# A change to a kernel

A Trainium2 kernel in raw Bass. Each change is traced through the code before it is run; then its result is given, and at the end why.

## The inputs

From the reference program:

~~~python
D_MODEL = 2048
BATCH = 1
SEQ = 256
DEPTH = 1
HEAD_DIM = 128
GRID_W = 64
Q_BLOCK = 128
EPS = 1e-6
A_HEADS = D_MODEL // (2 * HEAD_DIM)
A_KV_HEADS = A_HEADS // 4
A_GROUP = A_HEADS // A_KV_HEADS
A_ROPE_THETA = 10000.0
AXIAL_DIM = HEAD_DIM // 2
B_VDIM = 2 * HEAD_DIM
B_HEADS = D_MODEL // (2 * B_VDIM)
PARTIAL_ROPE_DIM = HEAD_DIM // 4
PARTIAL_ROPE_THETA = 500000.0
A_Q = A_HEADS * HEAD_DIM
A_KV = A_KV_HEADS * HEAD_DIM
B_QK = B_HEADS * 2 * HEAD_DIM
B_V = B_HEADS * B_VDIM
D_IN = A_Q + 2 * A_KV + 2 * B_QK + B_V
D_MIX = A_Q + B_V
D_FF = 5632
DEPTH_2 = 2
CTX_LEN = 256
POOL_WIDTH = D_MODEL // 4
CONV_WIDTH = D_MODEL // 4
NA_WIDTH = D_MODEL - POOL_WIDTH - CONV_WIDTH
MIX_WIDTH = POOL_WIDTH + NA_WIDTH + CONV_WIDTH
POOL_WINDOWS = (2, 4, 8, 16)
POOL_GROUP = POOL_WIDTH // len(POOL_WINDOWS)
NA_HEAD_DIM = 64
NA_HEADS = NA_WIDTH // NA_HEAD_DIM
NA_KH = 8
NA_KW = 16
ROPE_THETA = 10000.0
CONV_K = 31
NORM_EPS = 1e-6
LN_EPS = 1e-5
OFF_A_V = 0
def setup_inputs(seed=0):
    out = dict(first_inputs(seed))
    for name, value in second_inputs(seed + 1).items():
        if name != "x":
            out[name + "_2"] = value
    return out
def setup_inputs(seed=0):
    import zlib
    import numpy as np
    out = dict(_drawn_inputs(seed))
    spreads = {}
    factors = {'ffn1_norm': 5.081,
     'mix_norm': 3.025,
     'a_q_norm': 8.0,
     'a_k_norm': 8.0,
     'b_q_norm': 4.934,
     'b_k_norm': 4.578,
     'b_subln': 5.887,
     'ffn2_norm': 8.0,
     'out_norm': 2.875,
     'ctx_2': 2.794,
     'b_mod_2': 8.0,
     'norm_g_2': 8.0,
     'pool_scale_2': 4.243,
     'na_rpb_2': 24.703,
     'conv_dw_b_2': 57.762,
     'conv_ln_g_2': 42.021,
     'conv_ln_b_2': 64.0,
     'conv_pw_b_2': 60.247,
     'final_norm_g_2': 21.201}
    for name, (base, spread) in spreads.items():
        noise = np.random.default_rng([zlib.crc32(name.encode()), seed]).standard_normal(out[name].shape)
        drawn = base * np.exp(spread * noise) if base else spread * noise
        out[name] = __import__('jax').numpy.asarray(drawn.astype(out[name].dtype))
    for name, factor in factors.items():
        out[name] = (out[name] * factor).astype(out[name].dtype)
    return out
~~~

## The kernel

This version passes the check below. Parts that the changes do not touch are left out, as marked.

~~~python
from contextlib import ExitStack
import numpy as np
import concourse.bass as bass
from concourse import mybir
F32 = mybir.dt.float32
F32R = mybir.dt.float32r
ACT = mybir.ActivationFunctionType
ALU = mybir.AluOpType
AX = mybir.AxisListType.X
P = 128
D = 2048
KT = D // P
L = 256
CH = 512
# ... lines 15 to 19 left out
A_HEADS, B_HEADS = 8, 4
# ... lines 21 to 23 left out
GRID = 64
NB = 192
# ... lines 26 to 32 left out
LOOK = 2
RING = 4
# ... lines 35 to 63 left out
def bias_rows(rpb):
# ... lines 65 to 69 left out
    first = np.clip(q_col - 8, 0, GRID - 16)
# ... lines 71 to 77 left out
        self.pieces, self.taken, self.groups, self.fulls, self.turns = pieces, taken, groups, fulls, turns
def build(nc, a, out, xs_dram, gate_rows):
    ctx = ExitStack()
    with ctx:
        sem_names = """raw0 raw1 raw2 raw3 hi_made lo_made pieces_used acc_done acc_taken tp_done tg_full tg_hi
# ... lines 83 to 89 left out
        S = {n: ctx.enter_context(nc.semaphore(n)) for n in sem_names}
        base = (nc.sbuf_base + 63) // 64 * 64
        top = [base]
        def at(name, offset, shape, dt=F32):
            top[0] = max(top[0], base + offset + 4 * int(np.prod(shape[1:])))
            return nc.alloc_sbuf_tensor_at(name, shape, dt, offset=base + offset)
        K1 = 1024
# ... lines 97 to 99 left out
        H = 32 * K1
        Q = 96 * K1
# ... lines 102 to 137 left out
        qkvg = at("qkvg", Q, [P, 4, 4, 2 * CH])
# ... lines 139 to 148 left out
        ya = at("ya", Q + 83 * K1, [P, 4, CH])
        gC = at("gC", Q + 91 * K1, [P, 4, CH])
        rot = at("rot", Q + 99 * K1, [P, 2, 2, L])
# ... lines 152 to 158 stand in the diff
        sT = at("sT", Q + 64 * K1, [P, 4, CH])
        cpw = at("cpw", Q + 73 * K1, [P, 4, CH])
        cpb = at("cpb", Q + 99 * K1, [P, CH])
        ball = at("ball", H + 39 * K1, [P, NA_H * 6 * GRID + L])
# ... lines 163 to 169 left out
        ident = keep("ident", [P, P])
# ... lines 171 to 190 left out
        mx = keep("mx", [P, 2, 2])
# ... lines 192 to 203 left out
        acc = [ctx.enter_context(nc.psum_tensor(f"acc{i}", [P, CH], F32)) for i in range(4)]
        tp = [ctx.enter_context(nc.psum_tensor(f"tp{i}", [P, CH], F32)) for i in range(2)]
        cgw = ctx.enter_context(nc.psum_tensor("cgw", [P, 2, CH], F32))
        cg = [cgw[:, i, :] for i in range(2)]
        phases = {}
        total = [0, 0, 0, 0, 0]
        def phase(name, pieces, taken, groups, fulls=0, turns=None):
# ... lines 211 to 231 left out
        for ly in range(2):
# ... lines 233 to 244 left out
        TG = ((1, 0, 0, 0), (1, 1, 2, 1), (0, 0, 8, 0), (2, 0, 4, 1), (2, 1, 6, 0), (3, 0, 18, 1), (3, 1, 20, 0),
# ... lines 246 to 277 left out
            m, q = divmod(g, 4)
            return 2 * m + q % 2, q // 2
        def kt_of(n):
# ... lines 281 to 287 stand in the diff
            return acc[e] if g % 2 == 0 else cg[e]
        def side_bank(ly, t):
            return (cg[0], cg[1], tp[0], tp[1])[t] if ly == 0 else tp[t]
# ... lines 291 to 296 left out
        def piece_of(ly, first, t):
            return first + (2 if ly else 1) * t
# ... lines 299 to 304 left out
        O_TURNED = (0, 1, 2, 3, 12, 13, 14, 15)
# ... lines 306 to 318 left out
        def first_bank(nt, c):
            return 2 * (c % 2) if nt == 2 else 0
# ... lines 321 to 325 left out
        def raw_piece(g):
            u, half = spot(g)
            return raw[:, u % RING, half * CH:(half + 1) * CH]
        def hi_piece(act, g):
            u, half = spot(g)
# ... lines 331 to 345 left out
        def chunk_pieces(pe, src, nt, p0, kts, bank, free, after=None, before=None, apart=False, between=None):
# ... lines 347 to 351 left out
            def low_product(j, t):
                last = mm_low(pe, bank[t][:], src(0, kt_of(j), t), (p0 + j) % RING, j == kts - 1)
                if j == kts - 1 and t < nt - 1:
                    last.then_inc(S["acc_done"], 1)
                if t == nt - 1:
                    last.then_inc(S["pieces_used"], 1)
# ... lines 358 to 390 left out
        def bank_done(eng, ph, nt, c, t, kts=16):
            if t < nt - 1:
                eng.wait_ge(S["acc_done"], ph.done + (nt - 1) * c + t + 1)
            else:
                eng.wait_ge(S["pieces_used"], ph.pieces + kts * (c + 1))
# ... lines 396 to 409 left out
        def pair_cols(lap, u, off, width):
            first = lap * P + (u * P + off)
            return slice(first, first + width)
        def na_groups(step, nt):
            for g in range(1, 8 * len(kinds_of(nt)) // 2 + 1):
                step(g)
# ... lines 416 to 430 left out
        def o_total(n):
            return B_HEADS + 8 * (3 if n > 0 else 0) + 8 * (2 if n > 1 else 0)
# ... lines 433 to 518 left out
        def _(act):
# ... lines 520 to 594 left out
            def stream(p0, chunks, kts=16, last=False, after=None):
                for c in range(chunks):
                    for j in range(LOOK, kts + (0 if last and c == chunks - 1 else LOOK)):
                        hi_piece(act, p0 + kts * c + j)
                        if after:
                            after(c, j)
# ... lines 601 to 792 left out
            units = 0
            for ly in range(2):
                nt = NT[ly]
                z_side = (ca0_side, ca1_side)[ly]
                def ca_side(c, j, ly=ly, nt=nt, z_side=z_side):
                    z_side(c, j)
                    ph = phases[f"ca{ly}"]
                    if c in (2, 4) and 5 <= j < 5 + nt:
# ... lines 801 to 804 left out
                        else:
                            act.activation(ca[:, 4, t], ca[:, 4, t], ACT.Silu).then_inc(S["ag_made"], 1)
# ... lines 807 to 814 left out
                    if (c, j) in pool_places(ly)[1]:
                        g = pool_places(ly)[1].index((c, j))
                        act.wait_ge(S["pl_done"], 4 * ly + g + 1)
                        act.activation(pdT[:, g, 0:nt * P], cg[g % 2][:, 0:nt * P], ACT.Copy).then_inc(S["pl_taken"], 1)
# ... lines 819 to 821 left out
                def gate_c(c, j, ly=ly, nt=nt):
                    if c == 0 and 5 <= j < 5 + nt:
                        act.wait_ge(S["acc_taken"], phases[f"ca{ly}"].taken + 5 * nt)
                        act.activation(gC[:, j - 5], ca[:, 2, j - 5], ACT.Silu).then_inc(S["gc_made"], 1)
# ... lines 826 to 831 left out
                def conv_silu(t, ly=ly, k0=k0):
                    act.wait_ge(S["cz_done"], k0 + t + 1)
                    for c in range(4):
                        ins = act.activation(sT[:, t, c * P:(c + 1) * P], side_bank(ly, t)[:, c * P:(c + 1) * P], ACT.Silu,
# ... lines 836 to 845 stand in the diff
                        turn_columns(2 * (p - 4))
                        turn_columns(2 * (p - 4) + 1)
                    if p == 15:
# ... lines 849 to 863 stand in the diff
                    if kinds[u % U][1] < 2:
                        act.activation(pr[:, s, 0:NK], pr[:, s, 0:NK], ACT.Exp, bias=nm4[:, s, 0:1], scale=-1.0,
                                       accum_out=sm4[:, s, 0:1]).then_inc(S["p_made"], 1)
# ... lines 867 to 872 left out
                def na_pt(u):
                    act.wait_ge(S["pt_done"], u0 + u + 1)
                    act.wait_ge(S["o_done"], 12 + v0 + max(u // 2 - 1, 0))
                    w = NK if kinds[u % U][1] < 2 else 2 * L
                    act.activation(pt[:, u % 4, 0:w], tp[u % 2][:, 0:w], ACT.Copy).then_inc(S["pt_taken"], 1)
                def step(g):
# ... lines 879 to 885 left out
                G = U // 2
# ... lines 887 to 892 left out
                def o_hi(n, ly=ly, nt=nt):
                    ph, dst = phases[f"mx{ly}"], hT[0][:, kt_of(n), 0:nt * P]
                    if n in O_TURNED:
                        k = O_TURNED.index(n)
                        act.wait_ge(S["tp_done"], ph.turns + k + 1)
                        act.activation(dst, o_bank(nt, k), ACT.Copy).then_inc(S["tg_hi"], 1)
                    else:
                        act.wait_ge(S["o_taken"], o_total(ly + 1))
# ... lines 901 to 936 left out
        def _(dve):
# ... lines 938 to 940 left out
            def group_lo(g, dst, dst_hi, src):
                dve.wait_ge(S["tg_hi"], g + 1)
                dve.tensor_tensor(dst, src, dst_hi, ALU.subtract).then_inc(S["tg_lo"], 1)
# ... lines 944 to 952 left out
            def x_lo(ph, v, c):
                for f in range(2):
                    dve.wait_ge(S["tg_hi"], ph.groups + 2 * c + f + 1)
# ... lines 956 to 960 left out
                    ins.then_inc(S["tg_lo"], 1)
# ... lines 962 to 983 left out
            def z_full(ph, src, n, streams):
                f0 = ph.fulls + later(streams)
                wait(dve, "tg_lo", ph.groups - ph.fulls + f0 + n - 1)
# ... lines 987 to 989 left out
            def z_lo(ph, n, streams):
                kt = kt_of(n)
                dve.wait_ge(S["tg_hi"], ph.groups + later(streams) + n + 1)
# ... lines 993 to 997 left out
                ins.then_inc(S["tg_lo"], 1)
# ... lines 999 to 1009 left out
            def gate_up(ph, gates, ly, extra):
# ... lines 1011 to 1014 left out
                for c in range(FC):
# ... lines 1016 to 1023 left out
                    for t in range(2):
                        dve.wait_ge(S["gate_act"], gates + 2 * c + t + 1)
# ... lines 1026 to 1034 left out
            def down_proj(ph, ly, after, apart=False):
                for c in range(4):
# ... lines 1037 to 1042 left out
                    for t in range(1 if apart and c == 3 else 0, 2):
                        down_take(ph, c, t)
            def both_chunks(ph, take, after):
                for p in range(LOOK, 32 + LOOK):
                    lo_piece(dve, ph.pieces + p)
                    c = 0 if p < 16 + LOOK else 1
                    after(c, p - 16 * c)
                    if p == 30:
                        dve.wait_ge(S["acc_done"], ph.done + 1)
                        take(0, 0)
                        dve.wait_ge(S["pieces_used"], ph.pieces + 28)
                        take(0, 1)
                dve.wait_ge(S["acc_done"], ph.done + 2)
# ... lines 1056 to 1062 stand in the diff
                        if extra:
# ... lines 1064 to 1070 stand in the diff
            dve.memset(dw[:], 0.0).then_inc(S["cols_taken"], 1)
            dve.wait_ge(S["cols_taken"], 2)
            dve.wait_ge(S["cols_made"], 1)
            dve.tensor_copy(vec[:], acc[0][:, 0:NV]).then_inc(S["cols_taken"], 1)
            for j in range(LOOK):
# ... lines 1076 to 1078 left out
            def rows_take():
                dve.wait_ge(S["cols_made"], 2)
                for dst, c0, c1 in ((bmod[:], 0, 96), (cvec[:], 96, 120), (dw[:, 0, 0:124], P, P + 124),
                                    (dw[:, 1, 0:124], 2 * P, 2 * P + 124)):
                    dve.tensor_copy(dst, tp[0][:, c0:c1]).then_inc(S["cols_taken"], 1)
# ... lines 1084 to 1198 left out
                dve.tensor_copy(ob[:, h], tp[1][:].rearrange("p (t n) -> p t n", n=L)).then_inc(S["o_taken"], 1)
# ... lines 1200 to 1289 left out
                dve.tensor_tensor(xv, acc[2 * (c % 2) + t][:], xv, ALU.add).then_inc(S["acc_taken"], 1)
# ... lines 1291 to 1377 left out
                    dve.tensor_tensor(xv, tm3[:], xv, ALU.add).then_inc(S["acc_taken"], 1)
# ... lines 1379 to 1392 left out
            units = 0
            for ly in range(2):
                nt = NT[ly]
                def ca_take(i, t, ly=ly, nt=nt):
                    if i == 0 and t == 0:
                        dve.wait_ge(S["xs_out"], XS_OUT[ly])
                    dve.tensor_copy(ca[:, CA[i][1], t], acc[first_bank(nt, i) + t][:]).then_inc(S["acc_taken"], 1)
                z_side = (ca0_side, ca1_side)[ly]
                def ca_side(c, j, ly=ly, nt=nt, z_side=z_side):
# ... lines 1402 to 1410 left out
                    if c == 4 and j in ((9, 10, 14, 15) if ly == 0 else (14, 15)):
# ... lines 1412 to 1417 left out
                        dve.tensor_tensor(ya[:, t], ya[:, t], ca[:, 4, t], ALU.mult).then_inc(S["py_taken"], 1)
# ... lines 1419 to 1423 left out
                def rope(c, j, ly=ly):
# ... lines 1425 to 1451 left out
                def conv_gate(t, ly=ly, nt=nt):
# ... lines 1453 to 1456 left out
                    if t:
                        dve.wait_ge(S["yc_made"], (4 if ly else 0) + t)
# ... lines 1459 to 1466 left out
                    ins.then_inc(S["yc_made"], 1)
                def conv_end(c, j, ly=ly, nt=nt):
# ... lines 1469 to 1481 left out
                for nm_, c0, n_, snt in SEGS[ly]:
# ... lines 1483 to 1489 left out
                    def take4(i, t, c0=c0, nm_=nm_, snt=snt):
                        if nm_ == "q":
                            dve.tensor_scalar(qk2[:, 0, 4 * i + t, 0:nt * P], turned_bank(ly, nm_, t), NA_D ** -0.5, None,
                                              ALU.mult).then_inc(S["acc_taken"], 1)
                        elif nm_ == "k":
                            dve.tensor_copy(qk2[:, 1, 4 * i + t], turned_bank(ly, nm_, t)).then_inc(S["acc_taken"], 1)
                        else:
# ... lines 1497 to 1503 stand in the diff
                G = U // 2
                def na_max(u):
                    s = u % 4
                    e, t = kinds[u % U]
                    dve.wait_ge(S["s_done"], 16 + u0 + u + 1)
                    if u == 0:
                        dve.wait_ge(S["nil_made"], ly + 1)
                    if u % (2 * U) == 0:
                        dve.wait_ge(S[f"bias_in{u // U // 2}"], 16 * (ly + 1))
                    if t < 2:
                        first = (2 * (2 * (u // U) + e) + t) * NB
                        w = ball[:, first:first + NB]
                        both = bass.AP(tensor=w.tensor, offset=w.offset, ap=[w.ap[0], [2 * NA_H * NB - first, 2], [1, NB]])
                        dve.tensor_tensor_reduce(pr[:, s, 0:NK].rearrange("p (s n) -> p s n", n=NB),
                                                 score_bank(u // 2, e)[:, 0:NK].rearrange("p (s n) -> p s n", n=NB), both, -1.0, 3e38,
                                                 ALU.add, ALU.min, nm4[:, s, 0:1]).then_inc(S["m_ready"], 1)
                    else:
                        for k in range(2):
                            cols = slice(k * L, (k + 1) * L)
                            ins = dve.tensor_tensor_reduce(pr[:, s, cols], score_bank(u // 2, e)[:, cols], nil, -1.0, 3e38, ALU.add, ALU.min,
                                                           nm4[:, s, k:k + 1])
                        ins.then_inc(S["m_ready"], 1)
                def na_gate(g):
# ... lines 1527 to 1533 stand in the diff
                    for k in range(n):
                        gv = qkvg[:, 3, t + k, g // G * P:(g // G + 1) * P].rearrange("p (e d) -> p e d", d=NA_D)
                        ins = dve.tensor_tensor(gv, gv, rr4[:, s:s + 2, k:k + 1].broadcast_to([P, 2, NA_D]), ALU.mult)
                    ins.then_inc(S["gr_made"], 1)
                def na_out(g):
                    t = kinds[2 * g % U][1]
                    n = 2 if t == 2 else 1
                    cols = slice(g % 2 * L, g % 2 * L + n * P)
                    block = qkvg[:, 3, t:t + n, g // G * P:(g // G + 1) * P]
                    dve.wait_ge(S["gt_done"], v0 + g + 1)
                    dve.tensor_copy(block, tok_tiles(acc[3][:, cols])).then_inc(S["gt_taken"], 1)
                    dve.wait_ge(S["o_done"], 12 + v0 + g + 1)
                    dve.wait_ge(S["gt_taken"], v0 + g + 1)
# ... lines 1547 to 1562 stand in the diff
                    if n in O_TURNED:
                        dve.tensor_tensor(low, o_bank(nt, O_TURNED.index(n)), high.bitcast(F32),
                                          ALU.subtract).then_inc(S["tg_lo"], 1)
# ... lines 1566 to 1573 stand in the diff
                        if i == 0:
                            dve.wait_ge(S["x4r_in"], 32 if ly == 0 else 48)
                        dve.wait_ge(S[f"gat_in{i}"], 16 * (ly + 1))
                    dve.wait_ge(S["acc_taken"], phases[f"o2{ly}"].taken + t - 1 + nt * i)
                    dve.tensor_tensor(tm2[:, t % 2], acc[first_bank(nt, i) + t][:], gatb[:, t // 2, cols], ALU.mult)\
# ... lines 1579 to 1586 left out
                        dve.tensor_tensor(xv, tm2[:, t % 2], xv, ALU.add).then_inc(S["acc_taken"], 1)
# ... lines 1588 to 1626 left out
        def _(pe):
# ... lines 1628 to 1644 left out
            def begin(ph):
                pe.wait_ge(S["tg_lo"], ph.groups)
                wait(pe, "acc_taken", ph.taken)
            def x_turn(ph, c, ready=None):
                if ready:
                    ready()
                for f in range(2):
                    wait(pe, "tg_lo", ph.groups + 2 * c + f - 1 if c else ph.groups)
# ... lines 1653 to 1656 left out
                    ins.then_inc(S["tp_done"], 1)
            def h_ready(nph, kt):
                pe.wait_ge(S["tg_lo"], nph.groups + kt // 2 + 1)
            def gate_up(ph, nph, gates, turn):
                def u_turn(c):
                    pe.wait_ge(S["acc_taken"], ph.taken + 2 * c + 2)
                    pe.wait_ge(S["cols_taken"], 7)
                    for f in range(2):
                        pe.wait_ge(S["tg_lo"], ph.groups + 2 * c + f - 1)
# ... lines 1666 to 1669 left out
                        ins.then_inc(S["tp_done"], 1)
                for c in range(FC):
                    p0 = ph.pieces + 32 * c
                    for j in range(32):
                        kt, half = spot(j)
# ... lines 1675 to 1677 left out
                        for t in range(2):
                            if kt == 0 and c == 0:
                                wait(pe, "acc_taken", ph.taken - 3 + 2 * half + t)
                            elif kt == 0 and half == 0:
                                pe.wait_ge(S["gate_act"], gates + 2 * (c - 1) + t + 1)
# ... lines 1683 to 1686 left out
                            if kt == KT - 1:
                                pe.wait_ge(S["lo_made"], p0 + j + 1)
                                last = mm_low(pe, acc[2 * half + t][:], h1[0][:, kt, t * P:(t + 1) * P],
                                              (p0 + j) % RING, True)
                                if t == 0:
                                    last.then_inc(S["acc_done"], 1)
                        if kt < KT - 1:
                            pe.wait_ge(S["lo_made"], p0 + j + 1)
                            for t in range(2):
                                last = mm_low(pe, acc[2 * half + t][:], h1[0][:, kt, t * P:(t + 1) * P],
                                              (p0 + j) % RING, False)
                        last.then_inc(S["pieces_used"], 1)
# ... lines 1699 to 1703 left out
            def down_proj(ph, gates, u_turn, after, apart=False):
                def last_rows(j):
                    pe.wait_ge(S["tg_lo"], ph.groups - (2 if kt_of(j) < FT - 4 else 0))
# ... lines 1707 to 1710 left out
                for c in range(4):
                    def free(t, c=c):
                        if c == 0:
                            pe.wait_ge(S["gate_act"], gates + 2 * FC)
# ... lines 1715 to 1719 left out
            def turned_stream(ph, ly, nm_, chunks, w, free):
                for c in range(chunks):
# ... lines 1722 to 1729 left out
                    def low_product(j, b):
                        last = pe.matmul(turned_bank(ly, nm_, b), lo[:, (p0 + j) % RING, b * P:(b + 1) * P],
                                         hT[0][:, kt_of(j), 0:w], start=False, stop=j == 15)
                        if j == 15 and b < 3:
                            last.then_inc(S["acc_done"], 1)
                        if b == 3:
                            last.then_inc(S["pieces_used"], 1)
# ... lines 1737 to 1748 left out
                                low_product(j, b)
            def pair_stream(ph, src, chunks, after):
                for c in range(chunks):
# ... lines 1752 to 1763 stand in the diff
                        wait(pe, "acc_taken", ph.taken + 2 * (c - 2) + t + 1)
                    def used(h, kt, t, c=c):
                        if c == 0 and ready and (h, t) == (0, 0):
                            ready(kt)
                        return src(h, kt, t)
                    chunk_pieces(pe, used, 2, ph.pieces + 16 * c, 16, acc[2 * (c % 2):2 * (c % 2) + 2], free,
                                 lambda j, c=c: after(c, j))
            def h1_tile(h, kt, t):
                return h1[h][:, kt, t * P:(t + 1) * P]
            def hT_tile(h, kt, t):
# ... lines 1774 to 1777 left out
            pe.transpose(acc[0][:, 0:NV], vrow[:], ident[0:NV, 0:NV]).then_inc(S["cols_made"], 1)
# ... lines 1779 to 1783 left out
            def rows_turn():
                pe.wait_ge(S["tg_lo"], phases["n1"].groups + 7)
# ... lines 1786 to 1803 left out
            def heads_turn(g):
                pos, half, _, bank = TG[g]
# ... lines 1806 to 1828 left out
            def turn_p(k, pv):
                pe.wait_ge(S["pn_made"], k + 1)
                if k == 0:
                    pe.wait_ge(S["tg_lo"], g0)
# ... lines 1833 to 1845 left out
            def diff_values(h):
                pe.wait_ge(S["cg_taken"], 9 + h)
                pe.wait_ge(S["acc_taken"], phases["i1"].taken + (16 if h < 2 else 18))
                if h:
                    pe.wait_ge(S["o_taken"], h)
# ... lines 1851 to 1889 left out
            for c, kt0, n in O_PARTS:
# ... lines 1891 to 1894 left out
                for k in range(n):
# ... lines 1896 to 1904 left out
                    for t in range(2):
                        last = mm_low(pe, acc[2 * (c % 2) + t][:], oT_hi[:, kt, t * P:(t + 1) * P], (ph.pieces + i) % RING,
# ... lines 1907 to 1940 left out
            def z_stream(ph, nph, nt, after):
                for p in range(32 if nt == 2 else 0):
                    c, j = shared(p)
                    kt = kt_of(j)
                    if c == 0:
                        pe.wait_ge(S["tg_lo"], nph.groups + j + 1)
# ... lines 1947 to 1953 left out
                    for t in range(2):
                        last = mm_low(pe, acc[2 * c + t][:], hT_tile(0, kt, t), (ph.pieces + p) % RING, j == KT - 1)
                        if j == KT - 1 and t == 0:
                            last.then_inc(S["acc_done"], 1)
                    last.then_inc(S["pieces_used"], 1)
                    after(*divmod(p, 16))
                for c in range(2 if nt == 2 else 0, 5):
# ... lines 1961 to 1964 left out
                    chunk_pieces(pe, hT_tile, nt, ph.pieces + 16 * c, 16, acc[b:b + nt], free, lambda j, c=c: after(c, j),
                                 (lambda j: pe.wait_ge(S["tg_lo"], nph.groups + j + 1)) if c == 0 else None)
            units = 0
            for ly in range(2):
                nt = NT[ly]
                def ca_side(c, j, ly=ly, nt=nt):
# ... lines 1971 to 1982 left out
                    if (c, j) in pool_places(ly)[0]:
                        g = pool_places(ly)[0].index((c, j))
                        if g == 0:
                            pe.wait_ge(S["ca_const_in"], 48 * (ly + 1))
                            pe.wait_ge(S["acc_taken"], phases[f"ca{ly}"].taken + 3 * nt)
                            pe.wait_ge(S["tg_lo"], phases[f"ca{ly}"].groups)
# ... lines 1989 to 2006 left out
                pe.wait_ge(S["tg_lo"], phases[f"ca{ly}"].groups)
# ... lines 2008 to 2028 left out
                def g_side(p, ly=ly, nt=nt):
                    for t in range(nt):
                        if p == 6 + t // 2:
# ... lines 2032 to 2038 stand in the diff
                    side = g_side if nm_ == "g" else lambda p: None
                    if nm_ in "qk":
                        free = (-3, -2, -1, 0) if ly == 0 else (-2, -2, -1, 0) if nm_ == "q" else (-1, 0, 0, 0)
                        turned_stream(phases[f"s{ly}{nm_}"], ly, nm_, n_, nt * P if nm_ == "q" else 2 * L, free)
# ... lines 2043 to 2049 stand in the diff
                G = U // 2
                pe.wait_ge(S["acc_taken"], phases[f"mx{ly}"].taken - 2)
                def na_scores(g):
                    pair, t = g // G, kinds[2 * g % U][1]
                    if g % G == 0:
                        pe.wait_ge(S["st_dve"], 8 * ly + pair + 1)
                    pe.wait_ge(S["m_ready"], 16 + u0 + 2 * max(g - 1, 0))
                    q, kk = qk2[:, 0, pair], qk2[:, 1, pair]
                    for e, half in ((0, 0), (1, 1), (0, 1), (1, 0)) if t < 2 else ():
                        r, q0, k0 = slice(e * NA_D, (e + 1) * NA_D), t * P + half * 64, FIRST_KEY[2 * t + half]
                        pe.matmul(score_bank(g, e)[half * 64:half * 64 + 64, 0:P], q[r, q0:q0 + 64], kk[r, k0:k0 + P], start=True,
# ... lines 2061 to 2072 left out
                def na_turn(u):
                    pe.wait_ge(S["p_made"], 16 + u0 + u + 1)
                    pe.wait_ge(S["pt_taken"], max(u0 + u - 1, 0))
                    for j in range(3 if kinds[u % U][1] < 2 else 4):
                        src = pr[:, u % 4, j * P:(j + 1) * P] if kinds[u % U][1] < 2 else \
                            pr[:, u % 4, (j % 2) * L + j // 2 * P:(j % 2) * L + j // 2 * P + P]
                        ins = pe.transpose(tp[u % 2][:, j * P:(j + 1) * P], src, ident[:])
                    ins.then_inc(S["pt_done"], 1)
                def na_gate(g):
                    t, c0 = kinds[2 * g % U][1], g % 2 * L
                    pe.wait_ge(S["gr_made"], v0 + g + 1)
                    pe.wait_ge(S["o_taken"], B_HEADS + v0 + max(g - 1, 0))
                    for k in range(2 if t == 2 else 1):
                        ins = pe.transpose(acc[3][:, c0 + k * P:c0 + (k + 1) * P],
                                           qkvg[:, 3, t + k, g // G * P:(g // G + 1) * P], ident[:])
                    ins.then_inc(S["gt_done"], 1)
                def na_values(g):
                    t, c0 = kinds[2 * g % U][1], g % 2 * L
                    w, local = (P, 1) if t < 2 else (L, 0)
                    pe.wait_ge(S["pt_taken"], u0 + 2 * g + 2)
                    cols = [pair_cols(0, g // G, e * NA_D, NA_D) for e in range(2)]
                    for j in range(2):
                        for e in range(2):
                            ins = pe.matmul(acc[2][e * NA_D:(e + 1) * NA_D, c0:c0 + w], qkvg[:, 2, 2 + j, cols[e]],
                                            pt[:, (2 * g + e) % 4, (j + local) * w:(j + local + 1) * w], start=(j == 0),
# ... lines 2098 to 2100 left out
                    for half in range(2 * local):
                        for e in range(2):
                            ins = pe.matmul(acc[2][e * NA_D:(e + 1) * NA_D, c0 + half * 64:c0 + half * 64 + 64],
                                            v_window(2 * t + half, cols[e]),
                                            pt[:, (2 * g + e) % 4, half * 64:half * 64 + 64], start=False, stop=(half == 1))
                    ins.then_inc(S["o_done"], 1)
                def step(g):
                    p = g // G
                    if g + 1 < 8 * G:
                        na_scores(g + 1)
# ... lines 2111 to 2118 stand in the diff
                pe.wait_ge(S["acc_taken"], phases[f"mx{ly}"].taken)
# ... lines 2120 to 2139 stand in the diff
                        o_turn(j + ring)
                    if ly == 0 and c and j in (8, 10):
                        t0 = j - 8
                        pe.wait_ge(S["acc_taken"], phases["o20"].taken + 4 * (c - 1) + t0 + 2)
                        z_turn(x4, t0, (c - 1) * CH)
# ... lines 2145 to 2151 stand in the diff
                        elif c > 1:
                            pe.wait_ge(S["acc_taken"], ph.taken + nt * (c - 2) + t + 1)
                    def x_ready(t):
# ... lines 2155 to 2157 left out
                    b = first_bank(nt, c)
                    chunk_pieces(pe, hT_tile, nt, ph.pieces + 16 * c, 16, acc[b:b + nt], free, lambda j, c=c: o2_side(c, j),
                                 (lambda j, ly=ly: pe.wait_ge(S["tg_lo"], phases[f"mx{ly}"].groups + j + 1))
# ... lines 2161 to 2165 left out
        def _(pool):
# ... lines 2167 to 2169 left out
            def ctx_load(c):
                if c == 0:
                    pool.wait_ge(S["tg_lo"], phases["d2"].groups)
# ... lines 2173 to 2185 left out
            for k, nm_ in enumerate(("a_q_norm", "a_k_norm", "b_q_norm", "b_k_norm")):
                pool.dma_start(gbc[:, k], row_bc(a[nm_], P)).then_inc(S["rope_in"], 16)
            for k, nm_ in enumerate(("b_lambda_q1", "b_lambda_k1", "b_lambda_q2", "b_lambda_k2")):
                pool.dma_start(lamv[:, k], row_bc(a[nm_], P)).then_inc(S["rope_in"], 16)
            pool.dma_start(sub_bc[:], row_bc(a["b_subln"], L)).then_inc(S["rope_in"], 16)
            pool.wait_ge(S["o_done"], 8 + B_HEADS)
# ... lines 2192 to 2201 left out
            for ly in range(2):
# ... lines 2203 to 2221 left out
                for h in range(2):
                    pool.dma_start(vw2[h][0:32, :], qkvg[96:P, 2, 0, h * CH:(h + 1) * CH]).then_inc(S["vw_in"], 16)
                    pool.dma_start(vw2[h][32:P, :], qkvg[0:96, 2, 1, h * CH:(h + 1) * CH]).then_inc(S["vw_in"], 16)
# ... lines 2225 to 2229 left out
                pool.wait_ge(S["yc_made"], (4 if ly else 0) + nt)
                pool.dma_start(vw1[0:96, :], qkvg[32:P, 2, 0, :]).then_inc(S["vw_in"], 16)
                pool.dma_start(vw1[96:P, :], qkvg[0:32, 2, 1, :]).then_inc(S["vw_in"], 16)
                pool.wait_ge(S["pieces_used"], phases[f"mx{ly}"].pieces)
# ... lines 2234 to 2237 left out
                pool.wait_ge(S["tg_lo"], phases[f"mx{ly}"].groups + 12)
# ... lines 2239 to 2247 left out
            pool.wait_ge(S["tg_lo"], phases["o21"].groups)
# ... lines 2249 to 2251 left out
def kernel(**inputs):
# ... lines 2253 to 2262 left out
    arrays.update(cosa=cosa, sina=sina, cosb=cosb, sinb=sinb, cosn=cosn, sinn=sinn, pmat=pool_matrices(),
                  ident=np.eye(P, dtype=np.float32))
# ... lines 2265 to 2268 left out
    gates = nc.dram_tensor("gate_rows", (2, 2, D), F32, kind="Internal").ap()
# ... lines 2270 to 2273 left out
~~~

## The check

Each version is built for the chip and then run in the instruction-level simulator with its race detector on. The run must end, and the outputs must be finite and agree with the reference within bounds. A version can fail by a data race, a semaphore race, a deadlock, NaN or inf, wrong values, a read of memory that it has not written, or a refusal by the build. The simulator fills memory that was never written with NaN and refuses most reads of bytes that still belong to an earlier tile. The race detector takes semaphore waits and drains, with what follows from them, as order. Queue order serves between TensorE's matmuls and transposes, except in the row-tile case below; on another engine it does not order a compute instruction's write after an earlier compute instruction's read, whatever the distance. It also counts as data races, when nothing orders them, two engines on one PSUM bank and 32-partition quadrant, reads included; two matmuls from different row tiles of one tiling mode into one bank and quadrant; and two Pool instructions in which different Q7 cores both read or both write the same 16 partitions, the cores being counted from each operand's start partition. A wait on an engine's compute instruction covers its earlier compute instructions. Most reads of SBUF or PSUM bytes last written under another tensor's name are refused, padding included.

## Change 1, to the kernel above

~~~diff
--- before.py
+++ after.py
@@ -152,7 +152,7 @@
         vw1 = at("vw1", Q + 99 * K1, [P, 2 * CH])
         vw2 = [at("vw2a", Q + 103 * K1, [P, CH]), at("vw2b", Q + 81 * K1, [P, CH])]
         pr = at("pr", H + 8 * K1, [P, 4, CH])
-        pt = at("pt", H + 31 * K1, [P, 4, CH])
+        pt = at("pt", H + 16 * K1, [P, 4, CH])
         ropn = at("ropn", Q + 81 * K1, [P, 2, L])
         rn = at("rn", Q + 101 * K1, [P, 2, 2, P])
         zb = qkvg[:, 3, :, CH:2 * CH]
@@ -281,7 +281,7 @@
             u, half = spot(n)
             return 2 * u + half
         def o_bank(nt, k):
-            return tp[k % 2][:] if nt == 4 else (tp[0], tp[1], acc[2], acc[3])[k % 4][:, 0:L]
+            return (cg[0], cg[1], tp[0][:], tp[1][:])[k % 4][:, 0:nt * P]
         def turned_bank(ly, nm_, b):
             return acc[(b + 2) % 4][:, 0:L] if ly and nm_ == "q" else acc[b][:]
         def score_bank(g, e):
@@ -836,10 +836,16 @@
                                              scale=cvec[:, 8 + 4 * ly + c:9 + 4 * ly + c],
                                              bias=cvec[:, 16 + 4 * ly + c:17 + 4 * ly + c])
                     ins.then_inc(S["s_made"], 1)
-                def gates(c, nt=nt, ly=ly):
-                    act.wait_ge(S["acc_taken"], phases[f"s{ly}g"].taken + nt * (c + 1))
-                    half = qkvg[:, 3, 0:nt, c * CH:(c + 1) * CH]
+                def gates(nt=nt, ly=ly):
+                    act.wait_ge(S["acc_taken"], phases[f"s{ly}g"].taken + nt)
+                    half = qkvg[:, 3, 0:nt, 0:CH]
                     act.activation(half, half, ACT.Silu).then_inc(S["gates_made"], 1)
+                def last_gates(t, nt=nt, ly=ly):
+                    bank_done(act, phases[f"s{ly}g"], nt, 1, t)
+                    if t == 0:
+                        act.wait_ge(S["yc_made"], (4 if ly else 0) + nt - 1)
+                    act.activation(qkvg[:, 3, t, CH:2 * CH], acc[first_bank(nt, 1) + t][:], ACT.Silu)\
+                       .then_inc(S["acc_taken"], 1)
                 def g_side(c, j, ly=ly, nt=nt):
                     p = 16 * c + j
                     if p in (4, 5):
@@ -849,15 +855,17 @@
                         act.wait_ge(S["z_made"], (5 if ly else 0) + 1)
                         act.activation(sv[:, 0:nt], sv[:, 0:nt], ACT.Sqrt).then_inc(S["cf_sd"], 1)
                     if p == 22:
-                        gates(0)
+                        gates()
                     for t in range(nt):
                         if p == piece_of(ly, 24, t):
                             conv_silu(t)
+                        if p == 31 and t < nt - 1:
+                            last_gates(t)
                 for k, (nm_, _, n_, _) in enumerate(SEGS[ly]):
                     stream(phases[f"s{ly}{nm_}"].pieces, n_, after=gate_c if k == 0 else g_side if k == 3 else None)
                 U = 6 if nt == 4 else 4
                 u0, v0, kinds = units, units // 2, kinds_of(nt)
-                gates(1)
+                last_gates(nt - 1)
                 def na_exp(u):
                     s = u % 4
                     act.wait_ge(S["m_ready"], 16 + u0 + u + 1)
@@ -1056,7 +1064,7 @@
                 take(1, 0)
                 dve.wait_ge(S["pieces_used"], ph.pieces + 32)
                 take(1, 1)
-            def stream(ph, chunks, nt, evac, last=False, extra=None, after=None, first=0):
+            def stream(ph, chunks, nt, evac, last=False, extra=None, after=None, first=0, by_scalar=False):
                 for c in range(first, chunks):
                     for j in range(LOOK, 16 + (0 if last and c == chunks - 1 else LOOK)):
                         lo_piece(dve, ph.pieces + 16 * c + j)
@@ -1064,7 +1072,7 @@
                             extra(c, j - LOOK)
                         if after:
                             after(c, j)
-                    for t in range(nt):
+                    for t in range(0 if by_scalar and c == chunks - 1 else nt):
                         bank_done(dve, ph, nt, c, t)
                         evac(c, t)
             dve.memset(ones[:], 1.0).then_inc(S["cols_taken"], 1)
@@ -1497,7 +1505,7 @@
                             bank = acc[first_bank(snt, i) + t]
                             dve.tensor_copy(qkvg[:, c0 // 2, t, bass.ds(i * CH, CH)], bank[:]).then_inc(S["acc_taken"], 1)
                     stream(phases[f"s{ly}{nm_}"], n_, snt, take4, extra=tap,
-                           after=rope if nm_ == "v" else conv_end if nm_ == "g" else None)
+                           after=rope if nm_ == "v" else conv_end if nm_ == "g" else None, by_scalar=nm_ == "g")
                 U = 6 if nt == 4 else 4
                 u0, v0, kinds = units, units // 2, kinds_of(nt)
                 dve.wait_ge(S["acc_taken"], phases[f"mx{ly}"].taken)
@@ -1527,7 +1535,7 @@
                     s, t = 2 * g % 4, kinds[2 * g % U][1]
                     n = 2 if t == 2 else 1
                     if g == 0:
-                        dve.wait_ge(S["gates_made"], 2 * (ly + 1))
+                        dve.wait_ge(S["gates_made"], ly + 1)
                     dve.wait_ge(S["p_made"], 16 + u0 + 2 * g + 2)
                     wait(dve, "gr_made", v0 + g - 1)
                     link(dve.reciprocal(rr4[:, s:s + 2, 0:n], sm4[:, s:s + 2, 0:n]))
@@ -1547,16 +1555,16 @@
                     dve.tensor_tensor(block, tok_tiles(acc[2][:, cols]), block, ALU.mult).then_inc(S["o_taken"], 1)
                 def step(g):
                     p = g // G
-                    na_gate(g - 1)
+                    if g < 8 * G:
+                        na_gate(g - 1)
                     for u in (2 * g + 2, 2 * g + 3):
                         if g + 1 < 8 * G:
                             na_max(u)
+                    if g == 8 * G - 1:
+                        na_gate(g)
+                    if g == 8 * G:
+                        o_low(0)
                     na_out(g - 1)
-                dve.wait_ge(S["yc_made"], (4 if ly else 0) + nt)
-                for u in range(4):
-                    na_max(u)
-                na_groups(step, nt)
-                units += 8 * U
                 def o_low(n, ly=ly, nt=nt):
                     dve.wait_ge(S["tg_hi"], phases[f"mx{ly}"].groups + n + 1)
                     high, low = (h[:, kt_of(n), 0:nt * P] for h in hT)
@@ -1566,8 +1574,12 @@
                     else:
                         dve.tensor_tensor(tok_tiles(low), head_rows(nt, n), tok_tiles(high.bitcast(F32)),
                                           ALU.subtract).then_inc(S["tg_lo"], 1)
-                for n in range(LOOK):
-                    o_low(n)
+                dve.wait_ge(S["yc_made"], (4 if ly else 0) + nt)
+                for u in range(4):
+                    na_max(u)
+                na_groups(step, nt)
+                units += 8 * U
+                o_low(1)
                 def add_gated(i, t, ly=ly, nt=nt):
                     cols = bass.ds(i * CH, CH)
                     if t == 0:
@@ -1752,12 +1764,13 @@
                     b = first_bank(2, c)
                     chunk_pieces(pe, src, 2, ph.pieces + 16 * c, 16, acc[b:b + 2],
                                  lambda t, c=c: pe.wait_ge(S["acc_taken"], ph.taken + 2 * (c - 2) + t + 1),
-                                 lambda j, c=c: after(16 * c + j))
-            def stream(ph, src, chunks, nt, before, after=lambda p: None):
+                                 lambda j, c=c: after(16 * c + j), apart=c == chunks - 1)
+            def stream(ph, src, chunks, nt, before, after=lambda p: None, apart=False):
                 for c in range(chunks):
                     chunk_pieces(pe, src, nt, ph.pieces + 16 * c, 16, acc,
                                  lambda t, c=c: wait(pe, "acc_taken", ph.taken + nt * (c - 1) + t + 1 if c else
-                                                     ph.taken + min(t + 1 - before, 0)), lambda j, c=c: after(16 * c + j))
+                                                     ph.taken + min(t + 1 - before, 0)), lambda j, c=c: after(16 * c + j),
+                                 apart=apart and c == chunks - 1)
             def stream2(ph, src, chunks, after, ready=None):
                 for c in range(chunks):
                     def free(t, c=c):
@@ -2032,7 +2045,7 @@
                             cv_turn(t)
                         if p == piece_of(ly, 20, t):
                             normed_turn(t)
-                        if p == piece_of(ly, 25, t):
+                        if p == min(piece_of(ly, 25, t), 27):
                             pointwise(t)
                 before = nt
                 for nm_, _, n_, snt in SEGS[ly]:
@@ -2043,7 +2056,7 @@
                     elif snt == 2:
                         pair_stream(phases[f"s{ly}{nm_}"], hT_tile, n_, side)
                     else:
-                        stream(phases[f"s{ly}{nm_}"], hT_tile, n_, snt, before, side)
+                        stream(phases[f"s{ly}{nm_}"], hT_tile, n_, snt, before, side, nm_ == "g")
                     before = snt
                 U = 6 if nt == 4 else 4
                 u0, v0, kinds = units, units // 2, kinds_of(nt)
@@ -2111,8 +2124,25 @@
                     for u in (2 * g, 2 * g + 1):
                         if g < 8 * G:
                             na_turn(u)
+                    if g == 8 * G:
+                        o_turn(0)
+                        o_turn(1)
                     na_gate(g - 1)
                     na_values(g - 1)
+                ring = 4
+                def o_turn(n, ly=ly, nt=nt, ring=ring):
+                    ph, kt, k = phases[f"mx{ly}"], kt_of(n), O_TURNED.index(n)
+                    if k >= ring:
+                        pe.wait_ge(S["tg_lo"], ph.groups + O_TURNED[k - ring] + 1)
+                    if k == 0:
+                        pe.wait_ge(S["m_ready"], 16 + units)
+                    if k in (2, 3):
+                        pe.wait_ge(S["pt_taken"], units + k - 3)
+                    for t in range(nt):
+                        src = ya[:, t, kt * P:(kt + 1) * P] if kt < 4 else gC[:, t, (kt - 12) * P:(kt - 11) * P]
+                        ins = pe.transpose(o_bank(nt, k)[:, t * P:(t + 1) * P], src, ident[:])
+                    ins.then_inc(S["tp_done"], 1)
+                units += 8 * U
                 na_scores(0)
                 pe.wait_ge(S["yc_made"], (4 if ly else 0) + nt)
                 na_scores(1)
@@ -2120,20 +2150,7 @@
                 na_turn(0)
                 na_turn(1)
                 na_groups(step, nt)
-                units += 8 * U
-                pe.wait_ge(S["pt_taken"], units)
-                ring = 8 // nt
-                def o_turn(n, ly=ly, nt=nt, ring=ring):
-                    ph, kt, k = phases[f"mx{ly}"], kt_of(n), O_TURNED.index(n)
-                    if k >= ring:
-                        pe.wait_ge(S["tg_lo"], ph.groups + O_TURNED[k - ring] + 1)
-                    if k in (2, 3):
-                        pe.wait_ge(S["o_taken"], o_total(ly + 1))
-                    for t in range(nt):
-                        src = ya[:, t, kt * P:(kt + 1) * P] if kt < 4 else gC[:, t, (kt - 12) * P:(kt - 11) * P]
-                        ins = pe.transpose(o_bank(nt, k)[:, t * P:(t + 1) * P], src, ident[:])
-                    ins.then_inc(S["tp_done"], 1)
-                for n in range(ring):
+                for n in range(2, ring):
                     o_turn(n)
                 def o2_side(c, j, ly=ly, nt=nt, ring=ring, o_turn=o_turn):
                     if c == 0 and j + ring in O_TURNED:
@@ -2145,7 +2162,9 @@
                 ph = phases[f"o2{ly}"]
                 for c in range(4):
                     def free(t, c=c, ph=ph, nt=nt, ly=ly):
-                        if c == 0:
+                        if c == 0 and t < 2:
+                            pe.wait_ge(S["m_ready"], 16 + units)
+                        elif c == 0 or (nt == 2 and c == 1):
                             pe.wait_ge(S["o_taken"], o_total(ly + 1))
                         elif nt == 4:
                             pe.wait_ge(S["acc_taken"], ph.taken + nt * (c - 1) + t + 1)
~~~

### Trace

1. Hunks in order.
- `pt` moves from H+31K to H+16K: 4·512·4 = 8 KiB, so H+16K..H+24K.
- `o_bank` becomes cg0, cg1, tp0, tp1 for both layers, width nt·128.
- ACT: `gates(c)` becomes one `gates()`; `last_gates(t)` applies Silu straight from an acc bank into `qkvg[:, 3, t, CH:2*CH]` and increments `acc_taken`.
- ACT: calls at p == 22, p == 31, and after the streams.
- DVE `stream`: `by_scalar` skips the last chunk's evacuation for "g".
- DVE: `gates_made` target 2(ly+1) becomes ly+1.
- DVE `step`: last `na_gate` one step earlier, `o_low(0)` before the last `na_out`; `o_low` defined earlier, `o_low(1)` left after.
- PE: `apart` on the last chunk of `pair_stream` and of "g" in `stream`.
- PE: `pointwise` place capped at 27.
- PE: `o_turn(0)`, `o_turn(1)` inside step 8G; ring 4; new waits.
- PE `free` in o2: t<2 of chunk 0 waits `m_ready`.

2. `pt`. `pr` is H+8K, 8 KiB, so it ends at H+16K: the two abut. `ball` starts at H+39K. The base of `hT` is in left-out lines. If hT[0] starts at H with 2 KiB per kt, the new `pt` is kt 8..11. Those n are not in `O_TURNED`, so `o_hi` waits `o_taken` at `o_total(ly+1)`, after every `na_values` read. No printed tensor occupies H+16K..H+24K during attention. Width read by `na_values` stays within the 384 or 512 columns that `na_pt` writes.

3. Does `kt_of` send the early turned groups clear of `pt` and `pr`? `spot` gives n=0→0, 1→2, 2→1, 3→3. On the same layout `o_hi(0..3)` touches H..H+8K, below `pr`; `o_low(0)` touches H+32K..H+34K, where the old `pt` lay and the new one does not. `o_low(3)` would cover H+38K..H+40K and meet `ball` at H+39K, which DVE read in `na_max`. DVE queue order does not serve for that, but `o_low(3)` waits `tg_hi` ← `tp_done` ← `o_turn`, which follows PE's wait for `m_ready` 16+units. Ordered.

4. Banks of `o_bank`. `score_bank(g,e)` uses cg for odd g; the last g is 8G−1 (23 or 15), odd. `o_turn(0)` waits `m_ready` 16+units. Is `units` already the new total there? `units += 8*U` now stands before `na_groups`, while `u0` was taken earlier; layer 0 gives 16+48 = 64, layer 1 gives 96. All `na_max` reads of cg and acc0/acc1 are done. k=2 is tp0 and waits `pt_taken` units−1 (last even u); k=3 is tp1 and waits units. Both are the last readers. The wait also separates the scores' row tiles from the full-array transposes.

5. Ring 4. `o_turn` n=12..15 have k=4..7 and are issued when j+4 is in `O_TURNED`, so j=8..11; each waits `tg_lo` for n=0..3, after both the ACT and the DVE read of the bank. No index is skipped: 0,1 in step 8G, 2,3 after the groups. `tp_done` therefore keeps order k+1.

6. o2 banks. nt=4, c=0: t=0,1 are acc0/acc1, free after `m_ready`; t=2,3 are acc2/acc3, and wait `o_taken`. nt=2: c=0 is acc0/1, c=1 is acc2/3 with `o_taken`, c>1 keeps its formula. Correct.

7. Deadlock at the group tail. DVE step 8G−1 runs `na_gate(8G-1)`, waiting `p_made` for all; the last `na_max` ran in step 8G−2, and the printed `na_exp` wait is `m_ready`. Earlier `na_pt` of group 8G−2 needs only `o_done` through `na_values(8G-4)`. Then `na_out(8G-2)`. Step 8G: `o_low(0)` waits ACT `o_hi(0)`, which waits `tp_done` from `o_turn(0)`. PE issues that before `na_gate(8G-1)` and `na_values(8G-1)`, so it does not need `na_out(8G-1)`. The last `na_pt` needs `o_done` only through `na_values(8G-3)`. The ACT lines around the calls are left out, but the printed waits contain no cycle. PE `na_gate(8G-1)` needs `o_taken` through `na_out(8G-3)`, done in DVE step 8G−2.

8. DVE reordering hazard: `rr4` slot s=2g%4 was last read by group g−2, and `wait(dve, "gr_made", v0 + g - 1)` covers it. Blocks of g=8G−1 and 8G−2 differ in t. Closed.

9. `acc_taken` now has two writers. Could ACT's increments meet a wait meant for DVE's? ACT runs `gates()` at p=22, waiting taken+nt, so all chunk-0 increments by DVE come first; this matters in layer 1, where PE chunk 1 does not wait for chunk 0. ACT then adds nt in order t. DVE's next printed wait is `acc_taken` at `mx.taken` before `na_max`, and its next takes follow. Total stays 2·nt. Ordered on every schedule.

10. `last_gates` data. It reads acc[first_bank(nt,1)+t] after `bank_done`: `acc_done` for t<nt−1, `pieces_used` for the last. PE writes the next bank meanwhile, a different bank, which the Trainium skill allows (collisions are per bank and quadrant). ScalarE may read PSUM and write SBUF. `na_scores(0)` waits `mx.taken` −2: for nt=4 acc0/1 are taken, for nt=2 chunk 0 is taken. The later full wait protects acc2/acc3.

11. The destination is `zb`. Can conv work still use it? `normed_turn` precedes `conv_silu(t)`, which waits `cz_done` on ACT, so a PE read there is ordered. `conv_gate`'s body is left out. The earlier DVE copy wrote the same bytes, with no wait printed between `else:` and `bank =`; its only printed cover was `bank_done` and the `yc_made` +t wait inside `conv_gate(nt-1)`, that is nt−1. `last_gates(0)` now waits exactly `yc_made` nt−1, and the rest follow on ACT. A DVE read of `zb` in the last `conv_gate` would be unordered on either engine; no printed line shows one.

12. Can p=31 hang? ACT has made hi piece 31 before `last_gates(0)`. PE's bank 0 needs hi and lo of pieces 28..31 only. `yc_made` nt−1 needs `conv_gate(nt-2)` on DVE at a place before lo piece 32, which would wait for ACT's hi piece 32. The place is in left-out `conv_end`. `pointwise` is at 25, 26, 27, 27 (layer 1: 25, 27), and ACT's `conv_silu(3)` is at p=27, after hi piece 27, waiting `normed_turn(3)` at PE p=23. So all pointwise inputs exist before 28, and no cycle is printed.

13. `apart`. The last four pieces fill RING=4; the cap at 27 keeps side work ahead of them. `low_product` increments `acc_done` for t<nt−1 and `pieces_used` at the last t for any nt. The `apart` branch is left out; `down_proj` already uses it with two tiles.

14. Gate readers. `na_gate` at g=0 waits `gates_made` ly+1 (one increment per layer) for the left half, and DVE waited `mx.taken` for the right half. `pr` writes over PE-read bytes: that same wait follows ACT's `pieces_used` wait, so every "g" matmul is done.

15. Forecast: no fault follows from the printed lines. The riskiest access is ACT's write into `zb`, closed as far as shown by `act.wait_ge(S["yc_made"], (4 if ly else 0) + nt - 1)` and `bank_done`; next is `o_turn(0)` on cg0, closed by `pe.wait_ge(S["m_ready"], 16 + units)`. Residual risk lies in the left-out `conv_gate`, `conv_end` and `apart` lines: a race first, a hang second. A pass is expected.

Verdict before the run: it passes the check (chance of passing: 75 in 100).

### Result

The version failed with a data race.

~~~text
PsumBankConflict: PSUM bank conflict (core 0): PE WRITE(acc3) and the earlier DVE READ(acc3) both use PSUM bank 3, partitions 0-31, and nothing orders them: the earlier instruction is DVE instruction #3209 and engine PE is only synchronized with DVE instructions through #3208.
Prior Instruction I-13962 : DVE TensorCopy wait:S[gt_done]>=23 out=[dt.float32@qkvg_94_set+14208:[[16384, 128], [1, 128]]] in=[dt.float32@acc3_set:[[512, 128], [1, 128]]]  update:S[gt_taken]++1
Current Instruction I-30665 :  PE Matmult wait:S[o_taken]>=26 out=[dt.float32@acc3_set+256:[[512, 128], [1, 128]]] in=[dt.float32@ident_119_set:[[128, 128], [1, 128]], dt.float32@qkvg_94_set+15232:[[16384, 128], [1, 128]]] start_tensor_calc=True stop_tensor_calc=True is_transpose=True tile_size=(128, 128) tile_position=(0, 0) 
~~~

## Trying a fix

The DVE copy waiting `gt_done` 23 is `na_out(22)` in layer 0; it reads `acc3`. The PE transpose into `acc3` column 256 waits `o_taken` 26 = 4+22, so it is `na_gate(23)`, and 26 covers only `na_out(21)`. Previously PE's `gr_made` wait supplied the rest: DVE ran `na_gate(23)` in step 24, after `na_out(22)`. The new lines under `if g == 8 * G - 1:` run it in step 23 before `na_out(22)`, so `gr_made` 24 precedes the copy: synchronized through #3208, copy #3209. The same loss exposes `acc2` to `na_values(23)`, and both banks in layer 1 at group 15. PE must wait for all of `na_out(g-1)`: `o_taken` `B_HEADS + v0 + g`. This keeps the early DVE gate; its final multiply also covers the `acc2` read.

~~~diff
--- before.py
+++ after.py
@@ -2095,5 +2095,5 @@
                     t, c0 = kinds[2 * g % U][1], g % 2 * L
                     pe.wait_ge(S["gr_made"], v0 + g + 1)
-                    pe.wait_ge(S["o_taken"], B_HEADS + v0 + max(g - 1, 0))
+                    pe.wait_ge(S["o_taken"], B_HEADS + v0 + g)
                     for k in range(2 if t == 2 else 1):
                         ins = pe.transpose(acc[3][:, c0 + k * P:c0 + (k + 1) * P],
~~~

For group 23 the wait becomes 27, which `na_out(22)` supplies; that needs `o_done` from `na_values(22)`, issued one PE step earlier, so no cycle arises. For earlier groups `gr_made` already follows the counted `o_taken`. Layer 1 asks 4+24+15 = 43, likewise met by `na_out(14)`. No space changes. What remains is a fault hidden behind this one, in the early turns, the o2 banks or layer 1's scalar evacuation. A pass is more likely than not. Chance of passing: 75 in 100.

The patched version passed the check.

The run confirms that `o_taken` through `na_out(g-1)` orders the `acc3` pair and that nothing else fails the check; the patched version was not run on a chip. The patch cures the fault. It keeps the early DVE gate but gives up letting PE's `na_gate(8G-1)` run beside `na_out(8G-2)`. In "its final multiply", "its" means `na_out(g-1)`. Moving DVE's `na_gate(g)` behind `na_out(g - 1)` would also mend it.

## Why change 1 failed

The check's rule that a wait on an engine's compute instruction covers its earlier compute instructions decides the case: before the change, PE's `gr_made` wait covered the copy because the gate followed it on DVE. A chip would be harmed when the two overlap: the Trainium skill's PSUM page says a TensorE write and a VectorE read on one bank and quadrant collide even at disjoint columns, with an error and wrong reads.

The trace in hindsight. Step 7 held the deciding fact and used it for one purpose only: "PE `na_gate(8G-1)` needs `o_taken` through `na_out(8G-3)`". It tested this for deadlock and never asked what then keeps `na_out(8G-2)` out of `acc[3]` while PE writes it.

Step 8, headed "DVE reordering hazard", checked `rr4` and the blocks in `qkvg` and closed there. It did not ask what the move of `na_gate` ahead of `na_out` does to PE's wait on `gr_made`.

The printed code showed the shared bank: `c0`, set to `g % 2 * L`, puts neighbouring groups in two halves of `acc[3]`, and `tok_tiles(acc[3][:, cols])` reads it. Step 15's ranking, with `zb` first, missed this bank, and its "no fault follows from the printed lines" was false. The patched version leaves the rest of the change as it was.

To carry over. When a producer's block is moved ahead of other work on its engine, list every wait on its semaphore and recount which earlier instructions that wait used to cover. Do so above all for reads of a PSUM bank whose other half the waiting engine writes.
